# A change to a kernel

A Trainium2 kernel in Tile. Each change is traced through the code before it is run; then its result is given, and at the end why.

## The inputs

From the reference program:

~~~python
D_MODEL = 1024
BATCH = 1
SEQ = 512
DEPTH = 1
DA_HEADS = 4
DA_HEAD_DIM = 64
DA_V_DIM = 2 * DA_HEAD_DIM
DA_QK_WIDTH = DA_HEADS * 2 * DA_HEAD_DIM
DA_WIDTH = DA_HEADS * DA_V_DIM
Q_BLOCK = 128
HB_HEADS = 4
HB_HEAD_DIM = 64
HB_WIDTH = HB_HEADS * HB_HEAD_DIM
MAX_NEG_LOGIT = 80.0
GC_HEADS = 4
GC_KEY_DIM = 32
GC_VAL_DIM = 64
GC_KEY_WIDTH = GC_HEADS * GC_KEY_DIM
GC_WIDTH = GC_HEADS * GC_VAL_DIM
GC_GATE_RANK = 16
GC_GATE_NORMALIZER = 16.0
CHUNK = 64
N_BRANCH = 3
D_FF = 4 * D_MODEL
N_MOD = 6
EPS = 1e-6
IN_SIZES = (DA_QK_WIDTH, DA_QK_WIDTH, DA_WIDTH,
            HB_WIDTH, HB_WIDTH, HB_WIDTH, HB_WIDTH, HB_WIDTH,
            GC_KEY_WIDTH, GC_KEY_WIDTH, GC_WIDTH, GC_WIDTH,
            GC_GATE_RANK, GC_GATE_RANK,
            N_BRANCH * D_MODEL)
D_IN = (2 * DA_QK_WIDTH + DA_WIDTH + 5 * HB_WIDTH + 2 * GC_KEY_WIDTH + 2 * GC_WIDTH
        + 2 * GC_GATE_RANK + N_BRANCH * D_MODEL)
kernel_name = "hybrid_diffattn_hgrn2_gla_encoder"
def setup_inputs(seed: int = 0) -> dict:
    key = jax.random.key(seed)
    ks = jax.random.split(key, 21)
    nrm = lambda k, shape, scale: jax.random.normal(k, shape, jnp.float32) * scale
    gain = lambda k, shape: 1.0 + 0.05 * jax.random.normal(k, shape, jnp.float32)
    return {
        "x": nrm(ks[0], (BATCH, SEQ, D_MODEL), 1.0),
        "c": nrm(ks[1], (BATCH, D_MODEL), 1.0),
        "ada_w": nrm(ks[2], (DEPTH, D_MODEL, N_MOD * D_MODEL), 0.5 * D_MODEL ** -0.5),
        "ada_b": nrm(ks[3], (DEPTH, N_MOD * D_MODEL), 0.02),
        "norm_mix_g": gain(ks[4], (DEPTH, D_MODEL)),
        "norm_mlp_g": gain(ks[5], (DEPTH, D_MODEL)),
        "w_in": nrm(ks[6], (DEPTH, D_MODEL, D_IN), D_MODEL ** -0.5),
        "diff_lambda": nrm(ks[7], (DEPTH, 4, DA_HEAD_DIM), 0.1),
        "diff_subln_g": gain(ks[8], (DEPTH, DA_V_DIM)),
        "hgrn_lb_logits": nrm(ks[9], (DEPTH, 2, HB_WIDTH), 0.1),
        "hgrn_norm_g": gain(ks[10], (DEPTH, HB_HEAD_DIM)),
        "gla_gate_w2": nrm(ks[11], (DEPTH, 2, GC_GATE_RANK, GC_KEY_WIDTH), GC_GATE_RANK ** -0.5),
        "gla_gate_b": nrm(ks[12], (DEPTH, 2, GC_KEY_WIDTH), 0.1),
        "gla_norm_g": gain(ks[13], (DEPTH, GC_VAL_DIM)),
        "w_up_a": nrm(ks[14], (DEPTH, DA_WIDTH, D_MODEL), DA_WIDTH ** -0.5),
        "w_up_b": nrm(ks[15], (DEPTH, HB_WIDTH, D_MODEL), HB_WIDTH ** -0.5),
        "w_up_c": nrm(ks[16], (DEPTH, GC_WIDTH, D_MODEL), GC_WIDTH ** -0.5),
        "w_out": nrm(ks[17], (DEPTH, D_MODEL, D_MODEL), D_MODEL ** -0.5),
        "mlp_w1": nrm(ks[18], (DEPTH, D_MODEL, D_FF), D_MODEL ** -0.5),
        "mlp_w2": nrm(ks[19], (DEPTH, D_FF, D_MODEL), D_FF ** -0.5),
        "final_norm_g": gain(ks[20], (D_MODEL,)),
    }
def setup_inputs(seed=0):
    import zlib
    import numpy as np
    out = dict(_drawn_inputs(seed))
    spreads = {}
    factors = {'norm_mix_g': 3.859,
     'diff_lambda': 4.482,
     'diff_subln_g': 43.869,
     'hgrn_norm_g': 8.0,
     'gla_gate_w2': 3.248,
     'gla_gate_b': 8.0,
     'gla_norm_g': 8.0,
     'norm_mlp_g': 8.0}
    for name, (base, spread) in spreads.items():
        noise = np.random.default_rng([zlib.crc32(name.encode()), seed]).standard_normal(out[name].shape)
        drawn = base * np.exp(spread * noise) if base else spread * noise
        out[name] = __import__('jax').numpy.asarray(drawn.astype(out[name].dtype))
    for name, factor in factors.items():
        out[name] = (out[name] * factor).astype(out[name].dtype)
    return out
~~~

## The kernel

This version passes the check below. Parts that the changes do not touch are left out, as marked.

~~~python
from collections import deque
from contextlib import ExitStack, nullcontext
import numpy as np
import concourse.bass as bass
import concourse.tile as tile
from concourse import mybir
from concourse.masks import make_identity
from concourse._compat import with_exitstack
F32 = mybir.dt.float32
F32R = mybir.dt.float32r
U8 = mybir.dt.uint8
AF = mybir.ActivationFunctionType
ALU = mybir.AluOpType
AX = mybir.AxisListType
PSUM = bass.MemoryType.PSUM
P = 128
S = 512
D = 1024
KT = D // P
FF = 4096
EPS = 1e-6
LEVELS = (64, 32, 16, 8, 4, 2, 1)
LD_W = LD_E = None
# ... lines 24 to 29 stand in the diff
CQ, CK, CV, CG, CLR = 2816, 2944, 3072, 3328, 3584
GT = 3616
COLS = {}
# ... lines 33 to 39 left out
def tile_trunk(ctx, tc, xT, cols, lam_p, w2blk, ada, slab, wtok, wlr, wck, wcq, wg, watt, wgate, wup_bc, wup_a, wout,
               w1, w2, negdist, lmask, bmask, outT):
    nc = tc.nc
    V, A, G, T = nc.vector, nc.scalar, nc.gpsimd, nc.tensor
    def pool_of(name, n, side="left"):
        return tc.tile_pool(name=name, bufs=n, side=side, reuse_waits="tile")
    const = ctx.enter_context(tc.tile_pool(name="const", bufs=1))
    wp = ctx.enter_context(tc.tile_pool(name="wp", bufs=3))
    xp = ctx.enter_context(tc.tile_pool(name="xp", bufs=8))
    ms_ = ExitStack()
    c2 = ms_.enter_context(pool_of("c2", 1))
    hp = ms_.enter_context(pool_of("hp", 16))
    gp = ms_.enter_context(pool_of("gp", 7))
    op = ms_.enter_context(pool_of("op", 8))
    vp = ms_.enter_context(pool_of("vp", 4))
# ... lines 55 to 61 stand in the diff
        return pm.tile([P, S], F32, tag="mm", name=name)
    def ps_lv(name):
        return pl.tile([P, S], F32, tag="lv", name=name)
# ... lines 65 to 75 stand in the diff
    V.memset(ones, 1.0)
    onesD = const.tile([P, P], F32R, name="onesD")
    V.memset(onesD.bitcast(F32), 1.0 / D)
    ones128 = c2.tile([P, P], F32, name="ones128")
    V.memset(ones128, 1.0 / P)
    blk64 = c2.tile([P, P], F32, name="blk64")
    V.memset(blk64, 0.0)
    V.memset(blk64[0:64, 0:64], 1.0 / 64)
# ... lines 84 to 89 stand in the diff
    nc.sync.dma_start(col, cols)
    def C(name, i=0, n=1):
        f, w = COLS[name]
        return col[:, f + i:f + i + n]
    cs = c2.tile([P, 8], F32, name="cs")
# ... lines 95 to 98 left out
    V.tensor_tensor(cs, C("c", 0, 8), ct, ALU.mult)
    x_t = []
    for k in range(KT):
# ... lines 102 to 124 stand in the diff
        V.tensor_tensor(t, y, y, ALU.mult)
        V.scalar_tensor_tensor(t, ms, EPS, t, ALU.add, ALU.mult)
        V.tensor_scalar(t, t, -0.5, 1.5, ALU.mult, ALU.add)
        V.tensor_tensor(y, y, t, ALU.mult)
    def rstd_of(ms, name, sl=slice(0, S), pool=None, newton=False):
        L = st(name + "l", pool=pool)
        A.activation(L[:, sl], ms[:, sl], AF.Ln, bias=eps[:, 0:1])
        A.activation(L[:, sl], L[:, sl], AF.Exp, scale=-0.5)
        if newton:
            t = st(name + "n", pool=pool)
            V.tensor_tensor(t[:, sl], L[:, sl], L[:, sl], ALU.mult)
            V.scalar_tensor_tensor(t[:, sl], ms[:, sl], EPS, t[:, sl], ALU.add, ALU.mult)
            V.tensor_scalar(t[:, sl], t[:, sl], -0.5, 1.5, ALU.mult, ALU.add)
            V.tensor_tensor(L[:, sl], L[:, sl], t[:, sl], ALU.mult)
        return L
    def split(src, name, pool=None, sl=slice(0, S), hi=None, lo=None, tag="t"):
        if hi is None:
            hi = pool.tile([P, S], F32R, tag=tag, name=name + "h")
            lo = pool.tile([P, S], F32R, tag=tag, name=name + "l")
        A.copy(hi[:, sl], src)
        V.tensor_tensor(lo[:, sl], src, hi[:, sl].bitcast(F32), ALU.subtract)
        return hi, lo
    queue = deque()
    def later(gen):
        queue.append(gen)
        return gen
    def pump(n):
        while queue and n > 0:
            try:
                next(queue[0])
                n -= 1
            except StopIteration:
                queue.popleft()
# ... lines 158 to 160 left out
    def weights(src, name, shape, eng=None, pool=None, high=True):
        with tc.high_priority(LD_W) if high else nullcontext():
            raw = wp.tile(shape, F32, tag="wr", name=name + "r", bufs=4)
            nc.sync.dma_start(raw, src)
            hi = (pool or wp).tile(shape, F32R, tag="wh", name=name + "h")
            lo = (pool or wp).tile(shape, F32R, tag="wl", name=name + "l")
            A.copy(hi, raw)
            (eng or V).tensor_tensor(lo, raw, hi.bitcast(F32), ALU.subtract)
        return hi, lo
    def mm3(ps, wh, wl, xh, xl, first, last):
        T.matmul(ps, wh, xh, start=first, stop=False)
        T.matmul(ps, wh, xl, start=False, stop=False)
        T.matmul(ps, wl, xh, start=False, stop=last)
    def square_sum(ms, src, name, first, last, eng, sls):
        hi, lo, sq = st(name + "h", F32R), st(name + "l", F32R), st(name + "s")
# ... lines 176 to 179 left out
        else:
            eng.tensor_tensor(sq[:, al], src[:, al], src[:, al], ALU.mult)
        V.tensor_tensor(lo[:, al], sq[:, al], hi[:, al].bitcast(F32), ALU.subtract)
# ... lines 183 to 218 stand in the diff
        for k in range(KT):
            mm3(ps, wh[:, k, :], wl[:, k, :], *hT[k], k == 0, k == KT - 1)
            yield
        return ps
    def proj_tok(u, evac):
        parts = [weights(wtok[u, :, i * 4:(i + 1) * 4, :], f"wt{u}{i}", [P, 4, 256]) for i in range(2)]
        for t2 in range(2):
            ps = ps_mm(f"tp{u}{t2}")
            for e in range(2):
                t = t2 * 2 + e
                o = ps[:, e * 256:(e + 1) * 256]
                for k in range(KT):
                    wh, wl = (w[:, k % 4, :] for w in parts[k // 4])
                    hh, hl = (h[:, t * P:(t + 1) * P] for h in hT[k])
                    T.matmul(o, hh, wh, start=k == 0, stop=False)
                    T.matmul(o, hh, wl, start=False, stop=False)
                    T.matmul(o, hl, wh, start=False, stop=k == KT - 1)
                    if k % 2:
                        yield
            evac(t2, ps)
    def sig_of(ps, name, pool=None):
        m, u = st(name + "m", pool=pool), st(name + "u", pool=pool)
# ... lines 241 to 247 stand in the diff
        u = st(name)
# ... lines 249 to 289 stand in the diff
    vals = [vlp.tile([P, 4, 256], F32, tag="v", name=f"val{i}") for i in range(2)]
    def v_evac(i):
        def f(t2, ps):
            with tc.high_priority(LD_E):
                A.copy(vals[i][:, t2 * 2:t2 * 2 + 2, :], ps.rearrange("p (t v) -> p t v", t=2))
        return f
# ... lines 296 to 332 stand in the diff
        Pf, X = st(n + "P"), st(n + "X")
        tot = sm.tile([P, 8], F32, tag="tot", name=n + "tot")
        G.memset(c3(X)[:, :, 0:1], 0.0)
        for c in range(4):
            o = c * P
            V.tensor_tensor_scan(Pf[:, o:o + P], ones, laf[:, o:o + P], 0.0, ALU.mult, ALU.add)
            V.tensor_tensor_scan(X[:, o + 1:o + P], ones[:, 0:P - 1], lab[:, o:o + P - 1], 0.0, ALU.mult, ALU.add)
        V.tensor_copy(tot[:, 0:4], c3(Pf)[:, :, P - 1])
# ... lines 341 to 347 stand in the diff
            p2, x2, a2, b2 = sp2(Pf), sp2(X), sp2(ea), sp2(eb)
            sh = [P, 256 // B, B]
            rf = p2[:, :, 0, B - 1:B].to_broadcast(sh)
# ... lines 351 to 358 stand in the diff
            if kf is kb:
                V.tensor_tensor(eb, eb, kf, ALU.mult)
# ... lines 361 to 375 stand in the diff
            V.tensor_tensor(o[:, sl], o[:, sl], mul[:, sl], ALU.mult)
            return o
        bc = lambda t, c0: t[:, c0:c0 + 3].unsqueeze(2).to_broadcast([P, 3, P])
# ... lines 379 to 405 left out
        for i_, pr in enumerate(pairs):
            o = ps_ms(f"{n}o{pr}")
            for c in range(4):
                cc = slice(c * P, (c + 1) * P)
# ... lines 410 to 414 left out
                for i, (l, r) in enumerate(todo):
                    T.matmul(o[:, cc], l, r, start=i == 0, stop=False, skip_group_check=True)
                for e in range(2):
# ... lines 418 to 434 stand in the diff
        ms = ps_ms(n + "ms")
        T.matmul(ms, blk, sq, start=True, stop=True)
        rs = rstd_of(ms, n + "rs", pool=pool)
        V.scalar_tensor_tensor(sq, o, g, rs, ALU.mult, ALU.mult)
        if extra is not None:
            t = st(n + "t", pool=pool)
            A.activation(t, extra, AF.Tanh, scale=0.5)
            V.scalar_tensor_tensor(extra, t, 1.0, extra, ALU.add, ALU.mult)
            V.scalar_tensor_tensor(sq, sq, 0.5, extra, ALU.mult, ALU.mult)
        return split(sq, n + "o", dst)
    ys = ExitStack()
    cp = [ys.enter_context(pool_of(f"cp{i}", 12, "right")) for i in range(2)]
    hg = []
    for j in range(2):
        kf, laf = hg_prep(slab_ps[j], j, 0, cp[j])
        kb, lab = hg_prep(slab_ps[2 + j], j, 1, cp[j])
        q = st(f"hgq{j}", pool=cp[j])
        r = sig_of(slab_ps[4 + j], f"hgs{j}")
        V.scalar_tensor_tensor(q, slab_ps[4 + j], 64 ** -0.5, r, ALU.mult, ALU.mult)
        hg.append((q, kf, kb, laf, lab))
    sg = [None] * 4
    def gsilu(i, src, n):
        ps = yield from proj(src, n)
        sg[i] = st(n + "s", pool=sgp)
        with tc.high_priority(LD_E):
            A.copy(sg[i], ps)
    gl = {}
    def gl_gates():
        ps = yield from proj(wlr, "clr")
# ... lines 464 to 472 left out
    def gl_key():
        ps = yield from proj(wck, "ck")
        gl["k"] = st("ckv", pool=glp)
        with tc.high_priority(LD_E):
            A.copy(gl["k"], ps)
    def gl_query():
        ps = yield from proj(wcq, "cq")
        gl["q"] = st("cqv", pool=glp)
        with tc.high_priority(LD_E):
            A.mul(gl["q"], ps, 32 ** -0.5)
    f_bi = later(proj_tok(0, v_evac(0)))
    f_bg = [later(gsilu(i, wg[i], f"bg{i}")) for i in range(2)]
    glp = cp[0]
    obc = [None] * 4
    for j in range(2):
        def done(pr, o, j=j):
            need(f_bg[j])
            obc[j] = head_norm(o, f"Hn{j}", blk64, C("g_hg"), sg[j], cp[j], op)
        if j == 1:
# ... lines 492 to 498 stand in the diff
        need(f_cg[pr])
        obc[2 + pr] = head_norm(o, f"Gn{pr}", blk64, C("g_gl"), sg[2 + pr], cp[0], op)
    av = [st(f"av{t}", pool=vp) for t in range(4)]
# ... lines 502 to 507 left out
    f_av = [later(proj_tok(2 + half, av_evac(half))) for half in range(2)]
    qk = [None] * 4
    def att_proj(hd):
        sc = 0.125 * 2.0 ** (2 * (hd + 1))
        ps = yield from proj(watt[hd], f"aq{hd}")
        qh, ql = st(f"qh{hd}", F32R, xp), st(f"ql{hd}", F32R, xp)
        with tc.high_priority(LD_E):
            A.mul(qh, ps, sc)
            V.scalar_tensor_tensor(ql, ps, sc, qh.bitcast(F32), ALU.mult, ALU.subtract)
        ps = yield from proj(watt[4 + hd], f"ak{hd}")
        with tc.high_priority(LD_E):
# ... lines 519 to 525 stand in the diff
    ys.close()
    zs, ys = ExitStack(), ExitStack()
    oap = zs.enter_context(pool_of("oap", 8))
    fp = ys.enter_context(pool_of("fp", 8, "right"))
# ... lines 530 to 534 left out
    def attention(hd):
# ... lines 536 to 538 left out
        for qt in range(4):
# ... lines 540 to 562 left out
            for k in range(4):
                A.copy(wT[k][:, qs], ps[:, k * P:(k + 1) * P])
        o = ps_ms(f"oa{hd}")
        for k in range(4):
            T.matmul(o, av[k][:, hd * P:(hd + 1) * P], wT[k], start=k == 0, stop=k == 3)
        oa.append(head_norm(o, f"An{hd}", ones128, gsub, None, ep, oap))
    def merge_bc(m):
        ps = yield from proj(wgate[KT + m], f"gb{m}")
        gb = gate_of(ps, f"gbs{m}")
        ps = yield from proj(wgate[2 * KT + m], f"gc{m}")
        gc = gate_of(ps, f"gcs{m}")
        wh, wl = weights(wup_bc[m], f"ubc{m}", [P, 4, P])
        for b, g in ((0, gb), (2, gc)):
            ps = ps_mm(f"up{m}{b}")
            for k in range(2):
                mm3(ps, wh[:, b + k, :], wl[:, b + k, :], *obc[b + k], k == 0, k == 1)
                yield
# ... lines 580 to 593 stand in the diff
        if hd < 2:
            f_att.append(later(att_proj(hd + 2)))
# ... lines 596 to 604 left out
        ps = yield from proj(wgate[m], f"ga{m}")
# ... lines 606 to 610 left out
        wh, wl = weights(wup_a[m], f"ua{m}", [P, 4, P])
        ps = ps_mm(f"upa{m}")
# ... lines 613 to 627 left out
    gp = ctx.enter_context(pool_of("gp2", 3))
    h2p = ctx.enter_context(pool_of("h2p", 4))
    wp2 = ctx.enter_context(pool_of("wp2", 1))
    HALF = (slice(0, 256), slice(256, 512))
    ALL = slice(0, S)
    A11, A12, A22, S1, S2, S3, S4, A21 = range(8)
    H = 256
    x1 = []
# ... lines 636 to 641 left out
        ps = ps_mm(f"ou{m}{sl.start}")
# ... lines 643 to 645 left out
    def stat(ms, m, sl, eng=A):
        sls = [h for h in HALF if h.start >= sl.start and h.stop <= sl.stop]
        square_sum([ms[HALF.index(h)] for h in sls], x1[m], f"q{ms[0].name}{m}{sl.start}", m == 0, m == KT - 1, eng, sls)
# ... lines 649 to 662 left out
    def raw(k, f, n=1):
# ... lines 664 to 685 left out
    def small(name):
        return gp.tile([P, H], F32, tag="c", name=name, bufs=4)
# ... lines 688 to 692 left out
    for i, sl in enumerate(HALF):
# ... lines 694 to 711 left out
        p_ = wx if ring[0] % 4 == 0 else wp
        return [p_.tile(shape, F32R, tag="w" + e, name=name + e) for e in "hl"]
    def load(src, shape, name):
        t = wp.tile(shape, F32, tag="wr", name=name, bufs=4)
# ... lines 716 to 719 left out
        p_ = h1b if f % 16 > 7 else h1a
# ... lines 721 to 750 left out
        def out(self, j):
            f = 2 * self.u + j
            V.tensor_tensor(h1[f][1], self.r[j], h1[f][0].bitcast(F32), ALU.subtract)
# ... lines 754 to 761 left out
        def sum(self, key):
            if key in ("T1", "T3"):
                t = wp2.tile([P, 2, 512], F32, tag="wt", name=self.name + key, bufs=2)
                self.t.update({key: t[:, 0, :], {"T1": "T2", "T3": "T4"}[key]: t[:, 1, :]})
            a, b_ = {"T1": ("B12", "B11"), "T2": ("B22", "T1"), "T3": ("B22", "B12"), "T4": ("B21", "T2")}[key]
            V.tensor_tensor(self.t[key], self.b(a), self.b(b_), ALU.subtract)
# ... lines 768 to 791 left out
        def copy(self, key, bank):
            t = self.cp[key] = small(self.name + key)
            A.copy(t, self.ps[bank][:, 0:H])
        def add(self, i, j, bank, key):
            V.tensor_tensor(self.r[j][:, HALF[i]], self.ps[bank][:, 0:H], self.cp[key], ALU.add)
        def c11(self):
            self.r = [st(f"r{2 * self.u + j}") for j in range(2)]
            self.add(0, 0, "Y", "p1")
        c22 = lambda self: self.add(1, 1, "X", "p5")
# ... lines 801 to 809 left out
        def out(self, j):
            f = 2 * self.u + j
            V.tensor_tensor(h1[f][1], self.r[j], h1[f][0].bitcast(F32), ALU.subtract)
    class Down:
# ... lines 814 to 822 left out
        def prod(self, ks=range(KT), sl=ALL):
            if self.ps is None:
                self.ps = ps_mm(self.name)
            wh, wl = self.w
            for k in ks:
                xh, xl = h1[8 * self.g + k]
                mm3(self.ps[:, sl], wh[:, k, :], wl[:, k, :], xh[:, sl], xl[:, sl], k == 0, k == KT - 1)
        def out(self, sl=ALL):
            x = x1[self.m][:, sl]
            V.scalar_tensor_tensor(x, self.ps[:, sl], modc[:, 40 + self.m:41 + self.m], x, ALU.mult, ALU.add)
    def pair_stat(m, sl):
# ... lines 834 to 840 stand in the diff
        for ms, h in zip(ms3, HALF):
            if h.start >= sl.start and h.stop <= sl.stop:
                for i, t in enumerate(hl):
                    T.matmul(ms[:, h], onesD, t[:, h], start=m == 0 and i == 0, stop=m == KT - 1 and i == 1)
# ... lines 845 to 847 left out
    with tc.high_priority(LD_WM):
        for u in plain[:2]:
            for j in range(2):
                u.load(j)
# ... lines 852 to 860 stand in the diff
        p0.prod(0, 1)
        rstd2(1)
# ... lines 863 to 951 left out
        def frame(L, U, a, b, N, na, nb):
# ... lines 953 to 990 left out
            U.copy("p1", "X")
            U.prod(6)
# ... lines 993 to 1016 stand in the diff
            a, b = down[g - 1][2 * i:2 * i + 2]
            na, nb = down[g - (i < 3)][(2 * i + 2) % 8:(2 * i + 2) % 8 + 2]
            frame(L, unit[u], a, b, unit.get(u + 1), na, nb)
            L = unit[u]
        ms3 = [ps_ms(f"ms3{i}") for i in range(2)]
        dn = down[3]
        sq = {}
# ... lines 1024 to 1026 left out
        def norm(i):
            r, t = small(f"r3{i}"), small(f"r3t{i}")
            rstd_into(r, t, ms3[i][:, HALF[i]])
            return r
        def scale(i, r, m):
            if m % 2 == 0:
                sq["o"] = wp.tile([P, 2, H], F32, tag="wr", name=f"o{m}{i}", bufs=4)
            V.scalar_tensor_tensor(sq["o"][:, m % 2, :], x1[m][:, HALF[i]], C("g_fin", m), r, ALU.mult, ALU.mult)
            if m % 2:
                nc.sync.dma_start(outT[m - 1:m + 1, :, HALF[i]].rearrange("m p t -> p m t"), sq["o"])
# ... lines 1037 to 1057 left out
        h0, h1_ = HALF
        dn[6].prod(sl=h0)
        pair_sum(3, ALL, sq[3])
        sq[4] = pair_stat(4, ALL)
        sq[5] = pair_stat(5, ALL)
        dn[6].out(h0)
        sq[6] = pair_stat(6, h0)
# ... lines 1065 to 1089 stand in the diff
    return np.stack([w[:, s:s + n].reshape(-1, P, n).transpose(1, 0, 2) for s in starts])
def layout(x, c, ada_w, ada_b, norm_mix_g, norm_mlp_g, w_in, diff_lambda, diff_subln_g, hgrn_lb_logits, hgrn_norm_g,
# ... lines 1092 to 1095 left out
    cols = np.concatenate([
        colt(c[0]), colt(ada_b[0]), colt(norm_mix_g[0]), colt(norm_mlp_g[0]), colt(final_norm_g),
        np.concatenate([colt(hgrn_lb_logits[0, 0]), colt(hgrn_lb_logits[0, 1])], 1),
        diff_subln_g[0][:, None], np.tile(hgrn_norm_g[0], 2)[:, None], np.tile(gla_norm_g[0], 2)[:, None],
        gla_gate_b[0].T], 1)
# ... lines 1101 to 1116 stand in the diff
    w2 = mlp_w2[0].reshape(4, KT, P, KT, P).transpose(0, 3, 2, 1, 4)
    negdist = -np.abs(s[:, None] - np.arange(896)[None, :] + 384).astype(f32)
    return dict(
# ... lines 1120 to 1123 left out
        wgate=_units(w, [GT + P * i for i in range(24)]),
        wup_bc=_units(up_b, mcols), wup_a=_units(w_up_a[0], mcols), wout=_units(w_out[0], mcols),
        w1=w1, w2=w2,
        negdist=negdist, lmask=lmask, bmask=bmask)
# ... lines 1128 to 1140 left out
~~~

## The check

Each version is built for the chip and then run in the instruction-level simulator with its race detector on. The run must end, and the outputs must be finite and agree with the reference within bounds. A version can fail by a data race, a semaphore race, a deadlock, NaN or inf, wrong values, a read of memory that it has not written, or a refusal by the build. The simulator fills memory that was never written with NaN and refuses most reads of bytes that still belong to an earlier tile. Tile gives a tile its slot at its first write; tiles of one tag take their slots in the order in which the code first writes them, while other ready work may be reordered; a deadlock over slots is found when the kernel is built. The race detector takes semaphore waits and drains, with what follows from them, as order. Queue order serves between TensorE's matmuls and transposes, except in the row-tile case below; on another engine it does not order a compute instruction's write after an earlier compute instruction's read, whatever the distance. It also counts as data races, when nothing orders them, two engines on one PSUM bank and 32-partition quadrant, reads included; two matmuls from different row tiles of one tiling mode into one bank and quadrant; and two Pool instructions in which different Q7 cores both read or both write the same 16 partitions, the cores being counted from each operand's start partition. A wait on an engine's compute instruction covers its earlier compute instructions. Most reads of SBUF or PSUM bytes last written under another tensor's name are refused, padding included.

## Change 1, to the kernel above

~~~diff
--- before.py
+++ after.py
@@ -24,6 +24,8 @@
 LD_WM = LD_C = LD_N = LD_H = 200
 E40 = float(np.float32(np.exp(40.0)))
 BIG = 1e38
+AD0 = 5
+NW0, NWARM = 8, 4
 LAM_INIT = 0.8 - 0.6 * 1.0
 AQ, AK, AV = 0, 512, 1024
 BQ, BFF, BFB, BI, BG = 1536, 1792, 2048, 2304, 2560
@@ -55,7 +57,6 @@
     sm = ms_.enter_context(pool_of("sm", 4))
     pm = ctx.enter_context(tc.tile_pool(name="pm", bufs=3, space=PSUM))
     pl = ctx.enter_context(tc.tile_pool(name="pl", bufs=3, space=PSUM))
-    pt = ctx.enter_context(tc.tile_pool(name="pt", bufs=2, space=PSUM))
     def st(name, dt=F32, pool=None):
         return (pool or gp).tile([P, S], dt, tag="t", name=name)
     def ps_mm(name):
@@ -65,11 +66,13 @@
     def ps_ms(name):
         return pt.tile([P, S], F32, tag="ms", name=name)
     A.preload_act_table_set("natural_log_exp_and_others")
-    warm = st("warm", mybir.dt.bfloat16)
+    warm = c2.tile([P, S], mybir.dt.bfloat16, name="warm")
     V.memset(warm, 0.0)
-    wps = ps_mm("warm")
-    for i in range(6):
-        T.matmul(wps, warm[:, 0:P], warm, start=True, stop=True)
+    def heat(n):
+        ps = ps_mm("warm")
+        for i in range(n):
+            T.matmul(ps, warm[:, 0:P], warm, start=True, stop=True)
+    heat(NW0)
     ident = c2.tile([P, P], F32, name="ident")
     make_identity(nc, ident)
     ones = c2.tile([P, P], F32, name="ones")
@@ -84,6 +87,9 @@
     V.memset(blk64[64:128, 64:128], 1.0 / 64)
     eps = const.tile([P, 1], F32, name="eps")
     V.memset(eps, EPS)
+    m4080 = c2.tile([P, 2], F32, name="m4080")
+    V.memset(m4080[:, 0:1], -40.0)
+    V.memset(m4080[:, 1:2], -80.0)
     one1 = c2.tile([P, 1], F32, name="one1")
     V.memset(one1, 1.0)
     col = const.tile([P, NCOL], F32, name="col")
@@ -102,23 +108,17 @@
         t = st(f"x{k}", pool=xp)
         nc.sync.dma_start(t, xT[k])
         x_t.append(t)
-    def ada_unit(u, pool=None):
-        accs = [sm.tile([P, 256], F32, tag="acc", name=f"acc{u}{i}", bufs=6) for i in range(2)]
-        for i in range(2):
-            w = (pool or wp).tile([P, 4, 256], F32, tag="wr", name=f"ada{u}{i}", bufs=6 if pool else 4)
-            nc.sync.dma_start(w, ada[u, :, 4 * i:4 * i + 4, :])
-            for k in range(4):
-                kk = 4 * i + k
-                acc = accs[k % 2]
-                if kk < 2:
-                    V.tensor_scalar(acc, w[:, k, :], cs[:, kk:kk + 1], None, ALU.mult)
-                else:
-                    V.scalar_tensor_tensor(acc, w[:, k, :], cs[:, kk:kk + 1], acc, ALU.mult, ALU.add)
-        ps = ps_ms(f"adp{u}")
-        for i in range(2):
-            for j in range(2):
-                T.matmul(ps[:, 2 * i:2 * i + 2], accs[j][:, i * P:(i + 1) * P], ones[:, 0:2], start=j == 0, stop=j == 1)
-        return ps
+    cb = c2.tile([P, D], F32, name="cb")
+    modc = const.tile([P, 48], F32, name="modc")
+    def ada_load(u, pool=None):
+        w = (pool or wp).tile([P, D], F32, tag="wr", name=f"ada{u}", bufs=AD0 if pool else 4)
+        nc.sync.dma_start(w, ada[u])
+        return w
+    def ada_tile(u, w, c_):
+        o = modc[:, ADA_BLK[u]:ADA_BLK[u] + 1]
+        V.tensor_tensor_reduce(w, w, c_, scale=1.0, scalar=C("ada_b", ADA_BLK[u]), op0=ALU.mult, op1=ALU.add,
+                               accum_out=o)
+        return o
     def rstd_into(y, t, ms):
         A.activation(y, ms, AF.Ln, bias=eps[:, 0:1])
         A.activation(y, y, AF.Exp, scale=-0.5)
@@ -183,36 +183,101 @@
         for m, sl in zip(ms, sls):
             T.matmul(m[:, sl], onesD, hi[:, sl], start=first, stop=False)
             T.matmul(m[:, sl], onesD, lo[:, sl], start=False, stop=last)
-    msx = ps_ms("msx")
-    for k in range(KT):
-        square_sum([msx], x_t[k], f"sq{k}", k == 0, k == KT - 1, G if k % 3 == 1 else V, [slice(0, S)])
-    rx = rstd_of(msx, "rx")
-    modc = const.tile([P, 48], F32, name="modc")
-    def mod_cols(ps, i, blk):
-        V.tensor_tensor(modc[:, blk:blk + 1], ps[:, 2 * i:2 * i + 1], C("ada_b", blk), ALU.add)
-        return modc[:, blk:blk + 1]
+    def small_operands():
+        lbw = c2.tile([P, 8], F32, name="lbw")
+        lg = C("lbl", 0, 4)
+        V.tensor_tensor(lbw[:, 0:4], lg, lg, ALU.subtract)
+        A.activation(lbw[:, 0:4], lbw[:, 0:4], AF.Exp)
+        V.reciprocal(lbw[:, 4:8], lbw[:, 0:4])
+        V.tensor_tensor(lbw[:, 0:4], lbw[:, 0:4], lbw[:, 4:8], ALU.mult)
+        lb = c2.tile([P, 8], F32, name="lb")
+        V.tensor_tensor(lb[:, 0:4], lbw[:, 0:4], lbw[:, 0:4], ALU.subtract)
+        V.tensor_scalar(lb[:, 4:8], lb[:, 0:4], -1.0, 1.0, ALU.mult, ALU.add)
+        lamt = c2.tile([P, 256], F32, name="lamt")
+        nc.sync.dma_start(lamt, lam_p.partition_broadcast(P))
+        lamv = c2.tile([P, 4], F32, name="lamv")
+        lv = lamt.rearrange("p (a b d) -> p a b d", a=2, b=2)
+        V.tensor_tensor(lv[:, :, 0, :], lv[:, :, 0, :], lv[:, :, 1, :], ALU.mult)
+        V.tensor_reduce(lamv[:, 0:2], lv[:, :, 0, :], AX.X, ALU.add)
+        A.activation(lamv[:, 0:2], lamv[:, 0:2], AF.Exp)
+        V.tensor_tensor(lamv[:, 2:3], lamv[:, 0:1], lamv[:, 1:2], ALU.subtract)
+        neglam = lamv[:, 3:4]
+        V.tensor_scalar(neglam, lamv[:, 2:3], LAM_INIT, -1.0, ALU.add, ALU.mult)
+        gsub = c2.tile([P, 1], F32, name="gsub")
+        V.tensor_scalar(gsub, C("g_sub"), 1.0 - LAM_INIT, None, ALU.mult)
+        gb40 = c2.tile([P, 2], F32, name="gb40")
+        V.tensor_scalar(gb40, C("gate_b", 0, 2), 40.0, -1.0 / 16, ALU.add, ALU.mult)
+        masks = c2.tile([P, 6, 64], U8, name="masks")
+        lm = st("lm")[:, 0:384]
+        nc.sync.dma_start(lm, lmask)
+        V.tensor_copy(masks, lm.rearrange("p (l t) -> p l t", l=6))
+        bm = c2.tile([P, 3, P], F32, name="bm")
+        nc.sync.dma_start(bm, bmask)
+        w2b = c2.tile([32, 2, P], F32, name="w2b")
+        nc.sync.dma_start(w2b, w2blk)
+        nd = c2.tile([P, 896], F32, name="nd")
+        nc.sync.dma_start(nd, negdist)
+        return lb, neglam, gsub, gb40, masks, bm, w2b, nd
     amix = c2.tile([P, 8], F32, name="amix")
     hT = []
-    slab_ps = [ps_mm(f"sl{u}") for u in range(3)] + [ps_lv(f"sl{u + 3}") for u in range(3)]
-    with tc.tile_pool(name="ad0", bufs=6, side="right", reuse_waits="tile") as ad0:
-        def first(k):
-            ps = ada_unit(k, ad0)
-            sc = mod_cols(ps, 0, 8 + k)
-            sh = mod_cols(ps, 1, k)
+    ET = mybir.EngineType
+    ENGINES = {ET.PE, ET.DVE, ET.Activation, ET.Pool}
+    with tc.tile_pool(name="ad0", bufs=AD0, side="right", reuse_waits="tile") as ad0, \
+            tc.tile_pool(name="pc", bufs=1, space=PSUM) as pc, tc.manual_schedule(engines=ENGINES):
+        ws = []
+        def load_first(k):
+            aw = [ada_load(2 * k + i, ad0) for i in range(2)]
+            raw = wp.tile([P, 768], F32, tag="wr", name=f"wsl{k}r", bufs=4)
+            nc.sync.dma_start(raw, slab[k])
+            ws.append((aw, raw))
+        load_first(0)
+        load_first(1)
+        cps = pc.tile([P, D], F32, name="cps")
+        msx = ps_lv("msx")
+        for k in range(KT):
+            t, sq = st(f"cs{k}")[:, 0:P], st(f"sq{k}")
+            A.mul(t, ones, cs[:, k:k + 1])
+            A.activation(sq, x_t[k], AF.Square)
+            T.matmul(cps[:, k * P:(k + 1) * P], t, ident, start=True, stop=True)
+            T.matmul(msx, onesD.bitcast(F32), sq, start=k == 0, stop=k == KT - 1)
+        rx = st("rx")
+        A.activation(rx, msx, AF.Ln, bias=eps[:, 0:1])
+        A.activation(rx, rx, AF.Exp, scale=-0.5)
+        heat(NWARM)
+        slab_ps = [ps_mm(f"sl{u}") for u in range(3)] + [ps_lv(f"sl{u + 3}") for u in range(3)]
+        whl = {}
+        def scaled_x(k):
+            aw, raw = ws[k]
+            wh, wl = whl[k] = [wp.tile([P, 768], F32R, tag="w" + e, name=f"wsl{k}{e}") for e in "hl"]
+            A.copy(wh, raw)
+            G.tensor_tensor(wl, raw, wh.bitcast(F32), ALU.subtract)
+            sc = ada_tile(2 * k, aw[0], cps)
             V.scalar_tensor_tensor(amix[:, k:k + 1], sc, 1.0, C("g_mix", k), ALU.add, ALU.mult)
-            w = weights(slab[k], f"wsl{k}", [P, 768], G, high=False)
             hf = st(f"hf{k}")
-            G.tensor_tensor(hf, x_t[k], rx, ALU.mult)
-            A.activation(hf, hf, AF.Identity, bias=sh, scale=amix[:, k:k + 1])
-            hT.append(split(hf, f"h{k}", hp, tag="h"))
-            return w
-        ws = [first(0)]
+            V.scalar_tensor_tensor(hf, x_t[k], amix[:, k:k + 1], rx, ALU.mult, ALU.mult)
+            return hf
+        def shifted(k):
+            sh = ada_tile(2 * k + 1, ws[k][0][1], cps)
+            hT.append([hp.tile([P, S], F32R, tag="h", name=f"h{k}{e}") for e in "hl"])
+            A.activation(hT[k][0], hf, AF.Identity, bias=sh)
+            return sh
+        hf = scaled_x(0)
         for k in range(KT):
+            if k + 2 < KT:
+                load_first(k + 2)
+            else:
+                h = slice((k - 6) * S, (k - 5) * S)
+                A.copy(cb[:, h], cps[:, h])
+            sh = shifted(k)
+            f = hf
             if k + 1 < KT:
-                ws.append(first(k + 1))
-            wh, wl = ws[k]
+                hf = scaled_x(k + 1)
+            V.scalar_tensor_tensor(hT[k][1], f, sh, hT[k][0].bitcast(F32), ALU.add, ALU.subtract)
+            wh, wl = whl[k]
             for u in range(6):
                 mm3(slab_ps[u], wh[:, u * P:(u + 1) * P], wl[:, u * P:(u + 1) * P], *hT[k], k == 0, k == KT - 1)
+        lb, neglam, gsub, gb40, masks, bm, w2b, nd = small_operands()
+    pt = ctx.enter_context(tc.tile_pool(name="pt", bufs=2, space=PSUM))
     def proj(src, name):
         wh, wl = weights(src, name, [P, KT, P])
         ps = ps_mm(name + "p")
@@ -241,7 +306,7 @@
         V.tensor_scalar(m, ps, 40.0, None, ALU.min)
         A.activation(u, m, AF.Exp)
         A.activation(u, u, AF.Ln, bias=one1[:, 0:1])
-        G.tensor_tensor(m, m, u, ALU.subtract)
+        V.tensor_tensor(m, m, u, ALU.subtract)
         A.activation(m, m, AF.Exp)
         return m
     def gate_of(ps, name):
@@ -249,41 +314,6 @@
         with tc.high_priority(LD_E):
             A.activation(u, ps, AF.Tanh, scale=0.5)
         return u
-    lbw = c2.tile([P, 8], F32, name="lbw")
-    lg = C("lbl", 0, 4)
-    V.tensor_tensor(lbw[:, 0:4], lg, lg, ALU.subtract)
-    A.activation(lbw[:, 0:4], lbw[:, 0:4], AF.Exp)
-    V.reciprocal(lbw[:, 4:8], lbw[:, 0:4])
-    V.tensor_tensor(lbw[:, 0:4], lbw[:, 0:4], lbw[:, 4:8], ALU.mult)
-    lb = c2.tile([P, 8], F32, name="lb")
-    V.tensor_tensor(lb[:, 0:4], lbw[:, 0:4], lbw[:, 0:4], ALU.subtract)
-    V.tensor_scalar(lb[:, 4:8], lb[:, 0:4], -1.0, 1.0, ALU.mult, ALU.add)
-    lamt = c2.tile([P, 256], F32, name="lamt")
-    nc.sync.dma_start(lamt, lam_p.partition_broadcast(P))
-    lamv = c2.tile([P, 4], F32, name="lamv")
-    lv = lamt.rearrange("p (a b d) -> p a b d", a=2, b=2)
-    V.tensor_tensor(lv[:, :, 0, :], lv[:, :, 0, :], lv[:, :, 1, :], ALU.mult)
-    V.tensor_reduce(lamv[:, 0:2], lv[:, :, 0, :], AX.X, ALU.add)
-    A.activation(lamv[:, 0:2], lamv[:, 0:2], AF.Exp)
-    V.tensor_tensor(lamv[:, 2:3], lamv[:, 0:1], lamv[:, 1:2], ALU.subtract)
-    neglam = lamv[:, 3:4]
-    V.tensor_scalar(neglam, lamv[:, 2:3], LAM_INIT, -1.0, ALU.add, ALU.mult)
-    gsub = c2.tile([P, 1], F32, name="gsub")
-    V.tensor_scalar(gsub, C("g_sub"), 1.0 - LAM_INIT, None, ALU.mult)
-    gb40 = c2.tile([P, 2], F32, name="gb40")
-    V.tensor_scalar(gb40, C("gate_b", 0, 2), 40.0, None, ALU.add)
-    masks = c2.tile([P, 7, P], U8, name="masks")
-    for i in range(2):
-        n = 4 - i
-        t = st(f"lm{i}")
-        nc.sync.dma_start(t[:, 0:n * P], lmask[:, 4 * i:4 * i + n, :])
-        V.tensor_copy(masks[:, 4 * i:4 * i + n, :], t[:, 0:n * P].rearrange("p (l t) -> p l t", l=n))
-    bm = c2.tile([P, 3, P], F32, name="bm")
-    nc.sync.dma_start(bm, bmask)
-    w2b = c2.tile([32, 2, P], F32, name="w2b")
-    nc.sync.dma_start(w2b, w2blk)
-    nd = c2.tile([P, 896], F32, name="nd")
-    nc.sync.dma_start(nd, negdist)
     zs = ExitStack()
     sgp = zs.enter_context(pool_of("sgp", 4))
     vlp = zs.enter_context(pool_of("vlp", 2))
@@ -296,37 +326,32 @@
     c3 = lambda t: t.rearrange("p (c t) -> p c t", c=4)
     def hg_prep(ps, j, d, pool):
         n = f"hg{j}{d}"
-        m, t, la, y, k = (st(n + s, pool=pool) for s in "mtayk")
+        m, u, la, y, k = (st(n + s, pool=pool) for s in "mulyk")
         lbc, lc1 = lb[:, 2 * d + j:2 * d + j + 1], lb[:, 4 + 2 * d + j:4 + 2 * d + j + 1]
-        V.tensor_scalar(m, ps, -80.0, None, ALU.max)
-        V.tensor_scalar(t, ps, 40.0, 0.0, ALU.add, ALU.min)
+        V.tensor_scalar(m, ps, -40.0, None, ALU.max)
+        A.activation(u, ps, AF.Relu, bias=m4080[:, 0:1], scale=-1.0)
+        A.activation(k, ps, AF.Relu, bias=m4080[:, 1:2], scale=-1.0)
         A.activation(y, m, AF.Exp, scale=-1.0)
-        V.tensor_scalar(m, m, -40.0, None, ALU.max)
-        V.tensor_scalar(k, y, E40, None, ALU.min)
-        A.activation(la, k, AF.Ln, bias=one1[:, 0:1])
-        G.tensor_tensor(m, m, la, ALU.add)
-        G.tensor_tensor(la, t, la, ALU.subtract)
-        A.activation(k, m, AF.Exp, scale=-1.0)
-        V.tensor_scalar(k, k, lc1, None, ALU.mult)
-        V.tensor_scalar(y, y, lbc, 1.0, ALU.mult, ALU.add)
-        V.tensor_scalar(m, y, 2.0 ** -60, 1.0, ALU.mult, ALU.max)
-        V.tensor_scalar(y, y, 2.0 ** 60, None, ALU.min)
-        A.activation(m, m, AF.Ln)
-        A.activation(y, y, AF.Ln)
-        G.tensor_tensor(y, y, m, ALU.add)
-        G.tensor_tensor(la, la, y, ALU.add)
+        V.tensor_scalar(u, u, 40.0, None, ALU.min)
+        A.activation(la, y, AF.Ln, bias=one1[:, 0:1])
+        A.activation(u, u, AF.Exp, scale=-1.0)
+        V.scalar_tensor_tensor(u, y, lbc, u, ALU.mult, ALU.add)
+        A.activation(u, u, AF.Ln)
+        V.tensor_tensor(k, k, la, ALU.add)
+        A.activation(m, la, AF.Exp, scale=-1.0)
+        V.tensor_tensor(la, u, k, ALU.subtract)
+        V.scalar_tensor_tensor(k, m, lc1, y, ALU.mult, ALU.mult)
         return k, la
     def gl_prep(ps, d, pool):
         n = f"gl{d}"
         m, t, la = (st(n + s, pool=pool) for s in "mta")
         V.tensor_scalar(m, ps, C("gate_b", d), -40.0, ALU.add, ALU.max)
-        V.tensor_scalar(t, ps, gb40[:, d:d + 1], 0.0, ALU.add, ALU.min)
+        A.activation(t, ps, AF.Relu, bias=gb40[:, d:d + 1], scale=-1.0 / 16)
         A.activation(m, m, AF.Exp, scale=-1.0)
         A.activation(la, m, AF.Ln, bias=one1[:, 0:1])
-        G.tensor_tensor(la, t, la, ALU.subtract)
-        G.tensor_scalar(la, la, 1.0 / 16, None, ALU.mult)
+        V.scalar_tensor_tensor(la, la, -1.0 / 16, t, ALU.mult, ALU.subtract)
         return la
-    def scan_tile(n, pool, q, kf, kb, laf, lab, rows, vi, pairs, f_v, npump, done):
+    def scan_tile(n, pool, scp, q, kf, kb, laf, lab, rows, vi, pairs, f_v, npump, done):
         st = lambda name: pool.tile([P, S], F32, tag="t", name=name)
         nh = len(rows)
         step = P // nh
@@ -341,7 +366,8 @@
         V.tensor_tensor(tot[:, 4:8], c3(X)[:, :, P - 1], c3(lab)[:, :, P - 1], ALU.add)
         etot = sm.tile([P, 8], F32, tag="etot", name=n + "etot")
         A.activation(etot, tot, AF.Exp)
-        SC = [st(f"{n}sc{h}") for h in range(nh)]
+        SC = [scp.tile([P, S], F32, tag="t", name=f"{n}sc{h}") for h in range(nh)]
+        PK = [st(f"{n}pk{h}") for h in range(nh // 2)]
         for li, B in enumerate(LEVELS):
             ea, eb = st(f"{n}ea{B}"), st(f"{n}eb{B}")
             sp2 = lambda t: t.rearrange("p (n two b) -> p n two b", two=2, b=B)
@@ -351,8 +377,8 @@
             rb = x2[:, :, 1, 0:1].to_broadcast(sh)
             V.tensor_tensor(a2[:, :, 1, :], p2[:, :, 1, :], rf, ALU.subtract)
             V.tensor_tensor(a2[:, :, 0, :], rb, x2[:, :, 0, :], ALU.subtract)
-            G.tensor_tensor(b2[:, :, 0, :], rf, p2[:, :, 0, :], ALU.subtract)
-            G.tensor_tensor(b2[:, :, 1, :], x2[:, :, 1, :], rb, ALU.subtract)
+            V.tensor_tensor(b2[:, :, 0, :], rf, p2[:, :, 0, :], ALU.subtract)
+            V.tensor_tensor(b2[:, :, 1, :], x2[:, :, 1, :], rb, ALU.subtract)
             A.activation(ea, ea, AF.Exp)
             A.activation(eb, eb, AF.Exp)
             V.tensor_tensor(ea, ea, q, ALU.mult)
@@ -361,15 +387,20 @@
             else:
                 V.tensor_tensor(b2[:, :, 0, :], b2[:, :, 0, :], sp2(kf)[:, :, 0, :], ALU.mult)
                 V.tensor_tensor(b2[:, :, 1, :], b2[:, :, 1, :], sp2(kb)[:, :, 1, :], ALU.mult)
-            level_scores(n, B, ea, eb, rows, step, SC, None if li == 0 else masks[:, li - 1, :], npump)
+            level_scores(n, B, ea, eb, rows, step, SC, PK, li, npump)
         ks = st(n + "ks")
-        G.tensor_tensor(ks, kf, kb, ALU.add)
-        level_scores(n, 0, q, ks, rows, step, SC, masks[:, 6, :], npump)
+        V.tensor_tensor(ks, kf, kb, ALU.add)
+        level_scores(n, 0, q, ks, rows, step, SC, PK, 7, npump)
+        for h in range(nh):
+            pk = PK[h // 2].rearrange("p (h c t) -> p h c t", h=2, c=4)[:, h % 2]
+            for b in range(2):
+                bb = slice(64 * b, 64 * b + 64)
+                A.copy(c3(SC[h])[bb, :, bb], pk[bb])
         def e_of(name, c0, in0, in1, k, mul):
             o = st(n + name)
             sl = slice(c0 * P, c0 * P + 3 * P)
             if in0 is not None:
-                G.tensor_tensor(c3(o)[:, c0:c0 + 3], in0, in1, ALU.subtract)
+                V.tensor_tensor(c3(o)[:, c0:c0 + 3], in0, in1, ALU.subtract)
                 A.activation(o[:, sl], o[:, sl], AF.Exp)
             else:
                 A.activation(o[:, sl], k[:, sl], AF.Exp)
@@ -418,17 +449,29 @@
                     T.matmul(o[64 * e:64 * e + 64, cc], vals[vi][:, c, pr * P + 64 * e:pr * P + 64 * e + 64],
                              SC[2 * i_ + e][:, cc], start=False, stop=True, skip_group_check=True)
             done(pr, o)
-    def level_scores(n, B, ea, eb, rows, step, SC, mask, npump):
-        for h, r0 in enumerate(rows):
-            ps = ps_lv(f"{n}l{B}h{h}")
-            for c in range(4):
-                cc = slice(c * P, (c + 1) * P)
-                T.matmul(ps[:, cc], eb[r0:r0 + step, cc], ea[r0:r0 + step, cc], start=True, stop=True)
-            if mask is None:
-                A.copy(SC[h], ps)
+    def level_scores(n, B, ea, eb, rows, step, SC, PK, li, npump):
+        for h0 in range(0, len(rows), 2):
+            ps = ps_lv(f"{n}l{B}h{h0}")
+            p4 = ps.rearrange("p (h c t) -> p h c t", h=2, c=4)
+            for h in range(2):
+                rr = slice(rows[h0 + h], rows[h0 + h] + step)
+                for c in range(4):
+                    for b in range(2):
+                        s0, t0 = c * P + 64 * b, c * P + 64 * (b if li else 1 - b)
+                        T.matmul(p4[64 * b:64 * b + 64, h, c, :], eb[rr, s0:s0 + 64], ea[rr, t0:t0 + 64], start=True,
+                                 stop=True)
+            if li == 0:
+                for h in range(2):
+                    for b in range(2):
+                        bb, o = slice(64 * b, 64 * b + 64), 64 * (1 - b)
+                        A.copy(c3(SC[h0 + h])[bb, :, o:o + 64], p4[bb, h])
+            elif li == 1:
+                A.copy(PK[h0 // 2], ps)
             else:
-                V.copy_predicated(c3(SC[h]), mask.unsqueeze(1).to_broadcast([P, 4, P]), c3(ps))
-            pump(npump)
+                V.copy_predicated(PK[h0 // 2].rearrange("p (n t) -> p n t", n=8),
+                                  masks[:, li - 2, :].unsqueeze(1).to_broadcast([P, 8, 64]),
+                                  ps.rearrange("p (n t) -> p n t", n=8))
+            pump(2 * npump)
     def head_norm(o, n, blk, g, extra, pool, dst):
         sq = st(n + "sq", pool=pool)
         A.activation(sq, o, AF.Square)
@@ -492,7 +535,7 @@
             f_gl = [later(g) for g in (gl_gates(), gl_key(), gl_query())]
             f_cv = later(proj_tok(1, v_evac(1)))
             f_cg = [later(gsilu(2 + i, wg[2 + i], f"cg{i}")) for i in range(2)]
-        scan_tile(f"H{j}", cp[j], *hg[j], (0, 64), 0, (j,), f_bi, 2, done)
+        scan_tile(f"H{j}", cp[j], gp, *hg[j], (0, 64), 0, (j,), f_bi, 2, done)
     for g in f_gl:
         need(g)
     def gdone(pr, o):
@@ -519,7 +562,7 @@
             kh, kl = split(ps, f"k{hd}", xp)
         qk[hd] = (qh, ql, kh, kl)
     f_att = [later(att_proj(0)), later(att_proj(1))]
-    scan_tile("G", glp, gl["q"], gl["k"], gl["k"], gl[0], gl[1], (0, 32, 64, 96), 1, (0, 1), f_cv, 2, gdone)
+    scan_tile("G", glp, cp[1], gl["q"], gl["k"], gl["k"], gl[0], gl[1], (0, 32, 64, 96), 1, (0, 1), f_cv, 2, gdone)
     for g in f_av + f_att:
         need(g)
     zs.close()
@@ -580,14 +623,10 @@
             with tc.high_priority(LD_E):
                 V.scalar_tensor_tensor(g, g, 1.0, ps, ALU.add, ALU.mult)
         pp = st(f"part{m}", pool=fp)
-        G.tensor_tensor(pp, gb, gc, ALU.add)
+        V.tensor_tensor(pp, gb, gc, ALU.add)
         part.append(pp)
-        ada_late(8 + 2 * m)
-        ada_late(9 + 2 * m)
-    def ada_late(u):
-        ps = ada_unit(u)
-        for i in range(2):
-            mod_cols(ps, i, ADA_BLK[2 * u + i])
+        for u in range(16 + 4 * m, 20 + 4 * m):
+            ada_tile(u, ada_load(u), cb)
     for hd in range(4):
         for m in (2 * hd, 2 * hd + 1):
             later(merge_bc(m))
@@ -834,7 +873,10 @@
         hi, lo, sq = (h1a.tile([P, S], d, tag="h" + e, name=f"q{m}{sl.start}{e}")
                       for e, d in (("h", F32R), ("l", F32R), ("h", F32)))
         A.activation(hi[:, sl], x1[m][:, sl], AF.Square)
-        A.activation(sq[:, sl], x1[m][:, sl], AF.Square)
+        if sl == ALL:
+            A.activation(sq[:, sl], x1[m][:, sl], AF.Square)
+        else:
+            V.tensor_tensor(sq[:, sl], x1[m][:, sl], x1[m][:, sl], ALU.mult)
         V.tensor_tensor(lo[:, sl], sq[:, sl], hi[:, sl].bitcast(F32), ALU.subtract)
         return hi, lo
     def pair_sum(m, sl, hl):
@@ -852,9 +894,8 @@
         for i in range(3):
             plain[i // 2].hi(i % 2)
             plain[i // 2].lo(i % 2)
-    ET = mybir.EngineType
     sl = HALF[1]
-    with tc.manual_schedule(engines={ET.PE, ET.DVE, ET.Activation, ET.Pool}):
+    with tc.manual_schedule(engines=ENGINES):
         p0, p1, p2, p3 = plain
         p0.prod(0, 0)
         stat(ms2, KT - 1, sl)
@@ -993,24 +1034,26 @@
             U.copy("p5", "Z")
             U.prod(2)
             U.copy("u2", "X")
+            U.c11()
             nb.hi()
             nb.lo()
+            U.prod(7)
+            U.c22()
             if N:
                 N.hi("B11")
                 N.hi("B21")
                 N.lo("B11")
                 N.lo("B21")
-                N.sum("T1")
-                N.sum("T2")
-            U.prod(7)
-            U.c11()
             U.prod(3)
-            U.c22()
-            U.prod(4)
             U.c12()
             U.relu(1)
             U.act(1)
+            U.prod(4)
+            if N:
+                N.sum("T1")
             U.out(1)
+            if N:
+                N.sum("T2")
         L = p3
         for u in range(4, 16):
             g, i = divmod(u, 4)
@@ -1065,25 +1108,36 @@
         dn[7].prod(sl=h0)
         pair_sum(4, ALL, sq[4])
         pair_sum(5, ALL, sq[5])
+        pair_sum(6, h0, sq[6])
         dn[7].out(h0)
         sq[7] = pair_stat(7, h0)
-        dn[6].prod(sl=h1_)
-        pair_sum(6, h0, sq[6])
+        dn[6].prod(range(4), h1_)
         pair_sum(7, h0, sq[7])
         r = norm(0)
+        dn[6].prod(range(4, KT), h1_)
         dn[6].out(h1_)
         sq[6] = pair_stat(6, h1_)
         dn[7].prod(sl=h1_)
         pair_sum(6, h1_, sq[6])
+        scale(0, r, 0)
+        dn[7].out(h1_)
+        sq[7] = pair_stat(7, h1_)
+        pair_sum(7, h1_, sq[7])
+        for m in range(1, 4):
+            scale(0, r, m)
+        r1, t = small("r31"), small("r3t1")
+        A.activation(r1, ms3[1][:, h1_], AF.Ln, bias=eps[:, 0:1])
+        A.activation(r1, r1, AF.Exp, scale=-0.5)
+        V.tensor_tensor(t, r1, r1, ALU.mult)
+        scale(0, r, 4)
+        V.scalar_tensor_tensor(t, ms3[1][:, h1_], EPS, t, ALU.add, ALU.mult)
+        scale(0, r, 5)
+        V.tensor_scalar(t, t, -0.5, 1.5, ALU.mult, ALU.add)
+        scale(0, r, 6)
+        V.tensor_tensor(r1, r1, t, ALU.mult)
+        scale(0, r, 7)
         for m in range(KT):
-            scale(0, r, m)
-            if m == 3:
-                dn[7].out(h1_)
-                sq[7] = pair_stat(7, h1_)
-                pair_sum(7, h1_, sq[7])
-        r = norm(1)
-        for m in range(KT):
-            scale(1, r, m)
+            scale(1, r1, m)
 ADA_BLK = [b for j in range(8) for b in (8 + j, j)] + list(range(16, 24)) + \
     [b for j in range(8) for b in (32 + j, 24 + j)] + list(range(40, 48))
 def _units(w, starts, n=P):
@@ -1101,16 +1155,15 @@
     w2blk = np.zeros((32, 2, P), f32)
     w2blk[0:16, 0] = gla_gate_w2[0, 0]
     w2blk[16:32, 1] = gla_gate_w2[0, 1]
-    blocks = ada_w[0].reshape(KT, P, 48, P)
-    ada = np.stack([blocks[:, :, [ADA_BLK[2 * u], ADA_BLK[2 * u + 1]]].transpose(1, 0, 2, 3).reshape(P, KT, 256)
-                    for u in range(24)])
+    ada = ada_w[0].T.reshape(48, P, D)[ADA_BLK]
     slab_cols = [BFF, BFF + P, BFB, BFB + P, BQ, BQ + P]
     slab = np.concatenate([w[:, s:s + P].reshape(KT, P, P) for s in slab_cols], 2)
     up_b = np.concatenate([w_up_b[0], w_up_c[0]], 0)
     mcols = [P * m for m in range(KT)]
     s = np.arange(P)
     blk = lambda b: (s[:, None] // b) == (s[None, :] // b)
-    lmask = np.stack([blk(2 * b) & ~blk(b) for b in LEVELS[1:]] + [blk(1)], 1).astype(f32)
+    lmask = np.concatenate([(blk(2 * b) & ~blk(b))[:, 0:64] | (blk(2 * b) & ~blk(b))[:, 64:128] for b in LEVELS[2:]] +
+                           [blk(1)[:, 0:64] | blk(1)[:, 64:128]], 1).astype(f32)
     bmask = np.stack([(s[:, None] // 64) == (s[None, :] // 64)] +
                      [(s[:, None] // 32) == (2 * p + s[None, :] // 64) for p in range(2)], 1).astype(f32)
     w1 = mlp_w1[0].reshape(2, 4, P, 16, 2, P).transpose(3, 2, 4, 0, 1, 5).reshape(16, P, 4, 512)
~~~

### Trace

1. Hunks in order.
- Constants `AD0 = 5`, `NW0, NWARM = 8, 4`; pool `pt` (2 banks) now opens after the first phase.
- `warm` moves to `c2`; `heat(n)` takes one "mm" slot per call; `m4080` is new.
- `ada_unit` becomes `ada_load`/`ada_tile` ([P, 1024] tiles, reduce into `modc`); `cb` is new.
- First phase: manual schedule, PSUM pool `pc` with `cps` [P, 1024], `msx` on tag "lv", `small_operands()` at the end.
- `sig_of`, `scan_tile`, `merge_bc`: several `G` ops move to `V`.
- `hg_prep`, `gl_prep`: new algebra, ScalarE now reads `ps`.
- `scan_tile`/`level_scores`: `SC` from `scp`, new `PK`, 64×64 matmuls, two heads in one `ps`.
- `pair_stat`, `frame` and the tail: engine change and reordering.
- Host side: `ada` [48, P, D], `lmask` [P, 384].

2. PSUM space. `pm` 3 + `pl` 3 + `pc` (4096 B per partition, 2 banks) = 8 banks. `pc` closes before `pt` takes 2. The first phase no longer calls `ps_ms`, so `pt` exists before any call. The total stays at 8.

3. "mm" and "lv" slots. `heat(8)` and `heat(4)` tiles have no readers and free after their matmuls; `slab_ps[0..2]` then take three "mm" slots. `msx` holds one "lv" slot until `A.activation(rx, msx, AF.Ln...)`, issued before the slab matmuls, so `sl3..sl5` get three slots.

4. `cps`. `T.matmul(cps[:, k*P:(k+1)*P], t, ident, start=True, stop=True)`: k = 0..3 fill bank one, k = 4..7 bank two, each 128 columns inside one bank. Later starts clear bits, not data, and nothing accumulates. `t[p, m] = cs[p, k]`, so the output [m, n] is `cs[n, k]`, which is c[128k+n]. `ada[u][p, d] = ada_w[d, 128*ADA_BLK[u]+p]`, so the reduce gives the right dot product. `ADA_BLK[2k] = 8+k` is the scale and `ADA_BLK[2k+1] = k` the shift, as before. The reduce has one PSUM input, which is legal. `cb` halves are written at k = 6 and 7, before the late reads at u = 16..47. ScalarE and VectorE both read `cps`; one tensor, serialised by Tile per bank.

5. Can the load slots deadlock? `ad0` has 5 slots: ada0..3 first, ada4 at k = 0, and ada5 takes ada0's slot, freed by `scaled_x(0)`. At k = 1, ada6 needs ada1 (`shifted(0)`) and ada7 needs ada2 (`scaled_x(1)`), both issued at k = 0. At k = 5, ada14 and ada15 need ada9 and ada10, read at k = 4. In written order "wr" holds at most three raws of 4; "wh"/"wl" two of 3. `hp` holds 16 of 16. In `gp` (7), `cs{k}`/`sq{k}` free after their matmuls; then `rx`, two `hf` and `lm` are live. No cycle.

6. `hT`. `shifted(k)` reads the closure `hf` before it is rebound, and `f = hf` keeps it for the low part: `lo = (f + sh) - hi`. The value is `x*amix*rx + sh`, unchanged.

7. `hg_prep`, with z = `ps`. For z ≥ -40: relu terms are 0, `u = 1 + y*lb`, `la = ln(1+y*lb) - ln(1+y)`, `k = lc1*y/(1+y)`. For z = -60, lb = 0: `u = exp(-20)`, `k = 0`, so `la = -20 - 40 = -60`. For z < -80: `u = exp(-40)` and `k = -z-80` give z again. `u > 0` always, so `Ln` stays finite. `gl_prep`: `t = relu(-(ps+b+40)/16)`, `la = -la/16 - t`, equal to the old value. Whether `Relu` is in the preloaded set: relu is filler in every set.

8. `level_scores` layout. `p4[64b:64b+64, h, c, :]` covers columns 256h + 64c; all 512 columns × 128 partitions are written. li = 0 (B = 64) computes the off-diagonal blocks and copies them to `SC[..][bb, :, o:o+64]`; li = 1 copies everything to `PK`; li = 2..6 use masks 0..4 (B = 16..1), li = 7 uses mask 5 (diagonal). Within a 64 block, li = 1 entries survive only where the 32-blocks differ. The final `A.copy` fills the diagonal blocks from `pk[bb]`, same partitions. Every `SC` byte is written before the output matmuls.

9. Which PE tiles write each bank? First call, `scan_tile("H0", ..., (0, 64), ...)`, step 64, h0 = 0, one `ps`, one bank.
- h = 0: `eb[0:64, ...]`, `ea[0:64, ...]`, row tile 0; outputs on partitions 0:64 (b = 0) and 64:128 (b = 1), columns 0..255.
- h = 1: `eb[64:128, ...]`, row tile 64; the same partitions, columns 256..511.
Both heads use 64×64 tiles, one tiling mode. Matmul 9 (h = 1, c = 0, b = 0) writes quadrants 0–1 of the bank that matmul 7 (h = 0, c = 3, b = 0) writes, from a different row tile. The old code took `ps_lv(f"{n}l{B}h{h}")` per head, so one bank saw one row tile.

10. Does anything order the two groups? The loop issues 16 matmuls with nothing between them; `pump` comes after. The column ranges are disjoint, so no data dependency joins them, and h = 1 reads `ea`/`eb` already waited for at matmuls 1 and 2. Tile gives two TensorE instructions queue order only, and the check does not accept that across row tiles. The Trainium skill, "PSUM — Partial Sum Buffer", states that different row tiles may not use one bank at the same time, that software must synchronise them, and that disjoint columns do not help. This is a bank conflict on every schedule, first at H0, li = 0, again at every level and in the "G" scan with rows (0, 32) and (64, 96).

11. Later slot counts. `cp[j]` (12) holds q, kf, kb, laf, lab, Pf, X, one `PK`, `ea`, `eb`: 10, with `SC` moved to `gp`. In the "G" scan four `SC` go to `cp[1]` and two `PK` replace them in `cp[0]`, two fewer than before. The pumped work in `gp` is light beside 2 `SC`. The state lines of `scan_tile` are left out.

12. `frame` and tail. `U.c11()` follows `U.prod(2)` and reads "p1", copied earlier; `U.c22()` follows `U.prod(7)` and reads "p5". The bank map of `prod` and `c12` are left out. `dn[6].prod(range(4), h1_)` leaves a group open in an "mm" bank while `pair_sum` starts touch only "ms" banks. Tag "c" (4): `r`, `t`, `r1`, `t` fit. All of this runs after step 9.

13. Weighing. Space, slots and values of the printed lines close in steps 2–8, 11 and 12. A refusal at build time (an `F32R` activation output with bias, the reduce's scalar operand, or a builder check on the row tiles) is possible but not shown by printed lines. The conflict of steps 9–10 is certain on every schedule. The forecast is a data race, a PSUM bank conflict between row tiles in the first `level_scores` call.

Verdict before the run: it fails with a data race (chance of passing: 10 in 100).

### Result

The version failed with a data race.

~~~text
PsumBankConflict: PSUM bank conflict (core 0): PE WRITE(H0l64h0_689) and the earlier PE WRITE(H0l64h0_689) both use PSUM bank 4, partitions 0-31, and nothing orders them: the earlier instruction is PE instruction #359 and engine PE is only synchronized with PE instructions through #352. PSUM collision: two Tensor Engine matmuls from different row tiles (stationary operands at SBUF partitions 0 and 64, tiling mode 64x64) write the same PSUM bank quadrant (partitions 0-63 and 0-63) without ordering. The PE array runs different row tiles of one tiling mode concurrently; on trn2 this is NRT error 1004 (PSUM_COLLISION) at 4 or more fp32 columns per matmul and silently wrong sums at 1-2 columns.
Prior Instruction I-696 :  PE Matmult out=[dt.float32@H0l64h0_689_set+192:[[512, 64], [1, 64]]] in=[dt.float32@H0ea64_678_set+448:[[512, 64], [1, 64]], dt.float32@H0eb64_679_set+384:[[512, 64], [1, 64]]] start_tensor_calc=True stop_tensor_calc=True tile_size=(64, 64) tile_position=(0, 0) 
Current Instruction I-698 :  PE Matmult out=[dt.float32@H0l64h0_689_set+256:[[512, 64], [1, 64]]] in=[dt.float32@H0ea64_678_set+32832:[[512, 64], [1, 64]], dt.float32@H0eb64_679_set+32768:[[512, 64], [1, 64]]] start_tensor_calc=True stop_tensor_calc=True tile_size=(64, 64) tile_position=(64, 0) 
~~~

## Trying a fix

Steps 9 and 10 found this fault. I-696 writes `H0l64h0` at +192 from row tile 0, I-698 at +256 from row tile 64, both in bank 4. Each head needs its own `ps_lv` tile; the folded 64-column blocks, `PK` and pumping stay.

~~~diff
--- before.py
+++ after.py
@@ -452,24 +452,23 @@
     def level_scores(n, B, ea, eb, rows, step, SC, PK, li, npump):
         for h0 in range(0, len(rows), 2):
-            ps = ps_lv(f"{n}l{B}h{h0}")
-            p4 = ps.rearrange("p (h c t) -> p h c t", h=2, c=4)
-            for h in range(2):
-                rr = slice(rows[h0 + h], rows[h0 + h] + step)
+            for h in range(h0, h0 + 2):
+                ps = ps_lv(f"{n}l{B}h{h}")[:, 0:256]
+                p3 = ps.rearrange("p (c t) -> p c t", c=4)
+                pk = PK[h // 2][:, 256 * (h % 2):256 * (h % 2) + 256]
+                rr = slice(rows[h], rows[h] + step)
                 for c in range(4):
                     for b in range(2):
                         s0, t0 = c * P + 64 * b, c * P + 64 * (b if li else 1 - b)
-                        T.matmul(p4[64 * b:64 * b + 64, h, c, :], eb[rr, s0:s0 + 64], ea[rr, t0:t0 + 64], start=True,
+                        T.matmul(p3[64 * b:64 * b + 64, c, :], eb[rr, s0:s0 + 64], ea[rr, t0:t0 + 64], start=True,
                                  stop=True)
-            if li == 0:
-                for h in range(2):
+                if li == 0:
                     for b in range(2):
                         bb, o = slice(64 * b, 64 * b + 64), 64 * (1 - b)
-                        A.copy(c3(SC[h0 + h])[bb, :, o:o + 64], p4[bb, h])
-            elif li == 1:
-                A.copy(PK[h0 // 2], ps)
-            else:
-                V.copy_predicated(PK[h0 // 2].rearrange("p (n t) -> p n t", n=8),
-                                  masks[:, li - 2, :].unsqueeze(1).to_broadcast([P, 8, 64]),
-                                  ps.rearrange("p (n t) -> p n t", n=8))
+                        A.copy(c3(SC[h])[bb, :, o:o + 64], p3[bb])
+                elif li == 1:
+                    A.copy(pk, ps)
+                else:
+                    V.copy_predicated(pk.rearrange("p (n t) -> p n t", n=4),
+                                      masks[:, li - 2, :].unsqueeze(1).to_broadcast([P, 4, 64]), p3)
             pump(2 * npump)
     def head_norm(o, n, blk, g, extra, pool, dst):
~~~

Each bank now sees one row tile until its readers finish, and a reused slot waits for them. Two of three "lv" slots serve a pair; `pump` stays after the pair, so first writes of `SC` and `PK` keep their order. Only the 256 written columns are read, and the halves of `PK` match the final copy. The remaining risk is a fault after the first scan level that the first stop hid, or wrong values from left-out lines. Chance of passing: 77 in 100.

The patched version passed the check.

The pass confirms that one `ps_lv` tile per head removes the row-tile conflict and that the folded layout gives right values; it was not run on a chip. The patch cures the fault without a wait written between the heads, though each pair now takes two "lv" slots, and a reused slot waits for its readers. It gives up the joint evacuation: from li = 1 on, each pair takes two copies of 256 columns where the change had one of 512, and two "lv" slots, half used. The folded blocks, masks and `PK` stay.

## Why change 1 failed

The rule comes from the message and from the Trainium skill, "PSUM — Partial Sum Buffer": different row tiles of one tiling mode may not write one bank and quadrant unordered, even at disjoint columns. At 64 columns a chip would raise error 1004, so the harm is real. The earlier kernel was protected by one `ps_lv(f"{n}l{B}h{h}")` tile per head.

The trace in hindsight. Steps 9 and 10 decided it, and both hold.

Step 11's "The pumped work in `gp` is light beside 2 `SC`" is partly unchecked: the printed pumped generators of the H scans use tiles of `sgp`, `glp`, `vlp`, `wp` and `pm`, none of `gp`, and the rest of `gl_gates` is left out. Step 4 is false in "which is c[128k+n]": `cs` is `C("c", 0, 8)` multiplied by `ct`, not c itself; this has no bearing on the fault.

Steps 11 and 12 rested on left-out lines (the state part of `scan_tile`, the bank map of `prod`). The first run stopped before them; the patched version ran through them and passed.

The first result settles the build doubts of step 13: the version was built without refusal or slot deadlock. The pass of the patched version also bears out the values of steps 4 to 8 as a whole.

To carry over. When a change packs matmuls whose operands start at different SBUF partitions into one PSUM tile, list the row tile and output quadrants of each matmul. Unless something orders them, two row tiles of one tiling mode on one bank and quadrant collide whatever the columns, and TensorE queue order does not separate them.
